# A change to a kernel

A Trainium2 kernel in raw Bass. Each change is traced through the code before it is run; then its result is given, and at the end why.

## The inputs

From the reference program:

~~~python
D_MODEL = 1024
BATCH = 1
SEQ = 256
DEPTH = 2
HEAD_DIM = 64
ROT_DIM = HEAD_DIM // 4
ROPE_THETA = 500000.0
NORM_EPS = 1e-6
Q_BLOCK = 128
D_FF = 2816
NEG_INF = -1e30
A_GROUPS = 4
A_CHUNK = 128
A_WIDTH = A_GROUPS * HEAD_DIM
B_HEADS = 12
B_KV_HEADS = 3
B_WIDTH = B_HEADS * HEAD_DIM
B_KV_WIDTH = B_KV_HEADS * HEAD_DIM
CMP_LEN = 32
CMP_STRIDE = 16
CMP_HIDDEN = 256
SLC_BLOCK = 64
SLC_TOPN = 8
WINDOW = 512
N_BRANCH = 3
FORCE_SCORE = 1e4
C_HEADS = 8
C_WIDTH = C_HEADS * HEAD_DIM
IDX_HEADS = 4
IDX_DIM = 32
IDX_ROT = IDX_DIM // 4
DSA_TOPK = 256
D_HEADS = 8
D_WIDTH = D_HEADS * HEAD_DIM
MOBA_BLOCK = 256
MOBA_TOPK = 3
EVEN_SPLITS = (2 * A_WIDTH, B_WIDTH) + (B_KV_WIDTH,) * 6 + (B_HEADS * N_BRANCH,)
ODD_SPLITS = (C_WIDTH, HEAD_DIM, HEAD_DIM, IDX_HEADS * IDX_DIM, IDX_DIM, IDX_HEADS, D_WIDTH, D_WIDTH, D_WIDTH)
EVEN_IN = sum(EVEN_SPLITS)
ODD_IN = sum(ODD_SPLITS)
MIX_OUT = A_WIDTH + B_WIDTH
N_EVEN = (DEPTH + 1) // 2
N_ODD = DEPTH // 2
DEPTH_2 = 1
def setup_inputs(seed=0):
    out = dict(first_inputs(seed))
    for name, value in second_inputs(seed + 1).items():
        if name != "x":
            out[name + "_2"] = value
    return out
def setup_inputs(seed=0):
    import zlib
    import numpy as np
    out = dict(_drawn_inputs(seed))
    spreads = {}
    factors = {'ev_cmp_pos_k': 4.312,
     'g_mix_2': 3.409,
     'w1_2': 3.445,
     'w2_2': 3.109,
     'a0_2': 3.999,
     'k_k_2': 62.1,
     'k_a_2': 2.902,
     'lnx_g_2': 58.16,
     'lnx_b_2': 40.218,
     'b_rgate_2': 34.49,
     'b_igate_2': 18.587,
     'g_ffn_2': 2.749,
     'b_rg_2': 6.04,
     'b_re_2': 27.786,
     'g_final_2': 28.014,
     'conv_b_2': 7.695,
     'b_ada_f_2': 3.105}
    for name, (base, spread) in spreads.items():
        noise = np.random.default_rng([zlib.crc32(name.encode()), seed]).standard_normal(out[name].shape)
        drawn = base * np.exp(spread * noise) if base else spread * noise
        out[name] = jnp.asarray(drawn.astype(out[name].dtype))
    for name, factor in factors.items():
        out[name] = (out[name] * factor).astype(out[name].dtype)
    return out
~~~

## The kernel

This version passes the check below. Parts that the changes do not touch are left out, as marked.

~~~python
from contextlib import ExitStack
import numpy as np
import concourse.bass as bass
from concourse import mybir
ALU = mybir.AluOpType
ACT = mybir.ActivationFunctionType
F32 = mybir.dt.float32
F32R = mybir.dt.float32r
I32 = mybir.dt.int32
U32 = mybir.dt.uint32
AX = mybir.AxisListType
P = 128
T = 256
D = 1024
NEG = -1e30
RING = 4
SLOT = 2048
def ada_at(tag, u):
    return tag in ("f1_0", "f2_0", "f1_1", "f2_1") and (4 if tag == "f1_0" else 0) < u < 10
SPLIT_TAGS = {a + b for a in ("f1_0", "f2_0", "f1_1", "f2_1") for b in "gud"} | {"evin", "evout", "odin", "odout", "win2", "wout2"}
NAR = 29984
SRING = 5
N_EXP = 32
PAIRS = N_EXP // 2
# ... lines 25 to 31 stand in the diff
def expert_loads():
    o = []
    for i in range(NR + 1):
        for x in range(2):
            if i < NR:
                o.extend([(i, x, j) for j in tiles(i)])
        if i:
            o.extend([(i - 1, 2, j) for j in tiles(i - 1)])
    return o
def slot_order():
    o = []
    ada = [0]
    def units(tag, n):
        for u in range(n):
            o.extend([(tag + "g", u), (tag + "u", u), (tag + "d", u)])
            if ada_at(tag, u) and ada[0] < 32:
                o.append(("ada", ada[0]))
                ada[0] += 1
    units("f1_0", 11)
    o.extend([("evin", g, a) for g in range(5) for a in range(2)])
    o.extend([("cmpk", 0), ("cmpv", 0), ("cmpk", 1), ("cmpv", 1)])
    o.extend([("evout", g) for g in range(4)])
    units("f2_0", 11)
    units("f1_1", 11)
    o.extend([("odin", g, a) for g in range(5) for a in range(2)])
    o.extend([("odout", g) for g in range(4)])
    units("f2_1", 11)
    assert ada[0] == 32
    o.extend([("win2", g) for g in range(18)])
    o.extend([("pb", g) for g in range(2)] + [("pa", g) for g in range(2)])
    o.extend([("wout2", g) for g in range(4)])
    return o
def weight_rows():
    return slot_order() + [("moe" + x, e) for e in range(N_EXP) for x in "abd"] + [("c", 0)]
COLS = [
# ... lines 67 to 85 left out
COFF, NCOL = offsets(COLS)
KOFF, NCON = offsets(CONSTS)
# ... lines 88 to 121 left out
    def wait_ge(self, sem, value):
        if self.seen.get(id(sem), 0) < value:
            self.seen[id(sem)] = value
            self.eng.wait_ge(sem, value)
# ... lines 126 to 135 left out
SPLIT_NORM = {"f1_0": 0, "nm_0": 1, "f2_0": 2, "f1_1": 3, "nm_1": 4, "f2_1": 5, "mix2": 6}
XRES = {"f1_0": 0, "evout": 4, "f2_0": 8, "f1_1": 12, "odout": 16, "f2_1": 20, "wout2": 24, "moe": 28}
def split_tables(order):
    slots = [i for i, k in enumerate(order) if k[0] in SPLIT_TAGS]
    place, before, user, cyc = [], [], {}, 0
    for i in slots:
        cyc = (cyc + 1) % SRING
        if order[i][0] == "win2" and cyc < 2:
            cyc = 2
        if order[i] == ("odout", 0):
            cyc = 2
        if order[i][0] == "wout2":
            cyc = (2, 3, 0, 1)[order[i][1]]
        place.append(cyc)
        before.append(user.get(cyc))
        user[cyc] = len(place) - 1
    return slots, place, before
def build(nc, W, S, K, XI, POS, OUT):
    with ExitStack() as ctx:
        def sb(name, shape, dt=F32):
            return ctx.enter_context(nc.sbuf_tensor(name, shape, dt))
        def signals(names):
            return [ctx.enter_context(nc.semaphore(n)) for n in names.split()]
        order, rows = slot_order(), weight_rows()
        Z = nc.dram_tensor("slot_rows", (2 * T, D), F32, kind="Internal").ap()
        split_slots, split_place, split_before = split_tables(order)
        at = {order[i]: n for n, i in enumerate(split_slots)}
        ring = sb("ring", [P, RING, SLOT])
        with ExitStack() as c2:
            c2.enter_context(nc.sbuf_tensor("CGAP", [P, COFF["sgu_wT"][0]], F32))
            XW = c2.enter_context(nc.sbuf_tensor("XW", [P, 2, 2048], F32R))
            GT = c2.enter_context(nc.sbuf_tensor("GT", [P, 1024], F32R))
            HID = c2.enter_context(nc.sbuf_tensor("HID", [P, 2, 256], F32))
            c2.enter_context(nc.sbuf_tensor("KGAP", [P, NCOL + KOFF["madd0"][0] - COFF["sgu_wT"][0] - 4096 - 1024 - 512], F32))
            RG = c2.enter_context(nc.sbuf_tensor("RG", [P, NCON - KOFF["madd0"][0] + 2048], F32))
# ... lines 171 to 177 stand in the diff
            SENDS = c2.enter_context(nc.sbuf_tensor("SENDS", [P, 2, 1024], F32))
        cols = sb("cols", [P, NCOL])
        cons = sb("cons", [P, NCON])
        SQ = sb("SQ", [P, 8, T])
        XT = sb("XT", [P, 8, T])
        RS = sb("RS", [P, T])
        pos = sb("pos", [P, 2], I32)
        small = sb("small", [P, 512])
        acc = sb("acc", [P, 2, 256])
        with ExitStack() as c2:
            AR = c2.enter_context(nc.sbuf_tensor("AR", [P, NAR], F32))
        with ExitStack() as c2:
            HH = c2.enter_context(nc.sbuf_tensor("HH", [P, 8, T], F32R))
            HL = c2.enter_context(nc.sbuf_tensor("HL", [P, 8, T], F32R))
            AH = c2.enter_context(nc.sbuf_tensor("AH", [P, 4, T], F32R))
            AL = c2.enter_context(nc.sbuf_tensor("AL", [P, 4, T], F32R))
            AF = c2.enter_context(nc.sbuf_tensor("AF", [P, 4, 2, T], F32))
            c2.enter_context(nc.sbuf_tensor("WGAP", [P, NAR - 8192 - SRING * 4096], F32))
            WH = c2.enter_context(nc.sbuf_tensor("WH", [P, SRING, SLOT], F32R))
            WL = c2.enter_context(nc.sbuf_tensor("WL", [P, SRING, SLOT], F32R))
        with ExitStack() as c2:
            c2.enter_context(nc.sbuf_tensor("OGAP", [P, 5120], F32))
            OH = c2.enter_context(nc.sbuf_tensor("OH", [P, 8, T], F32R))
            OL = c2.enter_context(nc.sbuf_tensor("OL", [P, 8, T], F32R))
        with ExitStack() as c2:
            c2.enter_context(nc.sbuf_tensor("MGAP", [P, NAR - 640], F32))
            MK = c2.enter_context(nc.sbuf_tensor("MK", [P, 640], F32R))
        ps = ctx.enter_context(nc.psum_tensor("ps", [P, 8, 512], F32))
        d_pos, d_x, d_x2, d_ones, d_cons, d_cols, d_mats, d_out = signals("d_pos d_x d_x2 d_ones d_cons d_cols d_mats d_out")
        d_ring = signals("d_ring0 d_ring1 d_ring2 d_ring3")
        (v_own,) = signals("v_own")
        a_wh, v_wl, p_raw = signals("a_wh v_wl p_raw")
        (v_w0,) = signals("v_w0")
        a_sq, p_ss, a_rms, v_xn, a_hh, v_hl, v_eps = signals("a_sq p_ss a_rms v_xn a_hh v_hl v_eps")
        v_sq, v_rs, v_gu = signals("v_sq v_rs v_gu")
        p_gu, a_silu, v_mul, a_ah, v_al, p_dn, p_res, v_x = signals("p_gu a_silu v_mul a_ah v_al p_dn p_res v_x")
# ... lines 214 to 233 left out
        p_sx, p_xt, a_xh, v_xl, p_xs, a_xs, v_xs, a_xw = signals("p_sx p_xt a_xh v_xl p_xs a_xs v_xs a_xw")
        p_th, v_rm, a_os, v_os, p_sc = signals("p_th v_rm a_os v_os p_sc")
        d_wa, d_wb, d_wd = (d_x, d_x2, d_pos), (d_ones, d_cons, d_cols), (d_mats, d_ring[0], d_ring[1])
        d_mgu, d_md, d_sent = signals("d_mgu d_md d_sent")
        d_zero, d_back = d_ring[2], d_ring[3]
# ... lines 239 to 255 left out
        def carve(*segs):
            segs = [list(x) for x in segs]
            def get(n):
                for sg_ in segs:
                    if sg_[1] - sg_[0] >= n:
                        sg_[0] += n
                        return AR[:, sg_[0] - n:sg_[0]]
# ... lines 263 to 271 left out
        def place_read(n):
            k = order[split_slots[n]]
            tag, u = k[0], k[1]
            if tag[:-1] in FFNS:
                f = FFNS.index(tag[:-1])
                if tag[-1] in "gu":
                    return p_gu, 22 * f + 2 * u + 2
# ... lines 279 to 303 left out
        def dve_split_part(v, q, n, c):
# ... lines 305 to 310 left out
            elif n == 0:
# ... lines 312 to 320 left out
        TMP = AR[:, 2048:4096].rearrange("p (k t) -> p k t", k=8)
        DG = AR[:, 6144:6656].rearrange("p (n t) -> p n t", n=4)
# ... lines 323 to 331 left out
        def pe_two_norms(pe, q):
            q.wait_ge(v_mod, 32)
            q.wait_ge(v_sq, 20)
            for k in range(8):
                q.wait_ge(a_sq, 24 + k // 2 + 1)
                for th in range(2):
                    m = pe.matmul(ps[:, 6 + th, 0:2], SQ[:, k, th * 128:(th + 1) * 128], on2[:, k, :], start=k == 0, stop=k == 7)
# ... lines 339 to 348 left out
        def act_two_norms(act, q, x, shift):
            act.activation(warm, epsc, ACT.Sqrt)
            for i in range(4):
                q.wait_ge(*x(i))
                act.activation(SQ[:, 2 * i:2 * i + 2, :], XT[:, 2 * i:2 * i + 2, :], ACT.Square).then_inc(*q.up(a_sq))
# ... lines 354 to 362 left out
            for i in range(4):
                q.wait_ge(v_xn, i + 1)
                for k in (2 * i, 2 * i + 1):
                    ins = act.activation(SQ[:, k, :], SQ[:, k, :], ACT.Identity, bias=shift[:, k:k + 1])
                ins.then_inc(*q.up(a_sh))
                q.wait_ge(a_sh, i + 1)
                act.activation(HH[:, 2 * i:2 * i + 2, :], SQ[:, 2 * i:2 * i + 2, :], ACT.Copy).then_inc(*q.up(a_hh))
# ... lines 370 to 373 left out
        def dve_two_norms(v, q):
# ... lines 375 to 386 left out
            for i in range(5):
                if i < 4:
                    q.wait_ge(a_sq, 28 + i + 1)
                    q.wait_ge(p_row, 1)
                    v.tensor_tensor(SQ[:, 2 * i:2 * i + 2, :], TMP[:, 2 * i:2 * i + 2, :], ps[:, 5, 0:T].unsqueeze(1).broadcast_to([P, 2, T]), ALU.mult).then_inc(*q.up(v_xn))
                if i:
                    j = 2 * i - 2
                    q.wait_ge(a_hh, 4 * SPLIT_NORM["mix2"] + i)
                    v.tensor_tensor(HL[:, j:j + 2, :], SQ[:, j:j + 2, :], HH[:, j:j + 2, :].bitcast(F32), ALU.subtract).then_inc(*q.up(v_hl))
# ... lines 396 to 398 left out
        def pe_last_norm(pe, q):
            q.wait_ge(a_os, SENT + 2 * (NR - SENT))
            q.wait_ge(v_os, SENT + 2 * (NR - SENT))
            for k in range(8):
                q.wait_ge(a_sq, 36 + k // 2 + 1)
                for th in range(2):
                    m = pe.matmul(ps[:, 6 + th, 0:1], SQ[:, k, th * 128:(th + 1) * 128], KC("ones", 0, 1), start=k == 0, stop=k == 7)
# ... lines 406 to 408 left out
        def act_last_norm(act, q, x, gain, shift):
            act.activation(warm, epsc, ACT.Sqrt)
            for i in range(4):
                q.wait_ge(*x(i))
                act.activation(SQ[:, 2 * i:2 * i + 2, :], XT[:, 2 * i:2 * i + 2, :], ACT.Square).then_inc(*q.up(a_sq))
            q.wait_ge(p_ss, 9)
            act.activation(r1, ps[:, 6:8, 0:1].rearrange("p b n -> p (b n)"), ACT.Sqrt, scale=1.0 / D, bias=epsc).then_inc(*q.up(a_rms))
            for i in range(4):
                for k in (2 * i, 2 * i + 1):
                    ins = act.activation(SQ[:, k, :], XT[:, k, :], ACT.Copy, scale=gain[:, k:k + 1])
                ins.then_inc(*q.up(a_sq))
            for i in range(4):
                q.wait_ge(v_xn, 4 + i + 1)
                for k in (2 * i, 2 * i + 1):
                    ins = act.activation(SQ[:, k, :], SQ[:, k, :], ACT.Identity, bias=shift[:, k:k + 1])
                ins.then_inc(*q.up(a_sh))
        def dve_last_norm(v, q):
# ... lines 426 to 429 left out
            for i in range(4):
                q.wait_ge(a_sq, 40 + i + 1)
                q.wait_ge(p_row, 3)
                x = SQ[:, 2 * i:2 * i + 2, :]
# ... lines 434 to 439 left out
        def pe_late_norm(pe, q, tag, columns=False):
            q.wait_ge(*((d_ones, 16) if tag == "f1_0" else (d_cons, 16)))
            q.wait_ge(v_sq, 3 * LATE[tag] + 3)
            if columns:
                for th in range(2):
                    m = pe.matmul(ps[:, 7, th:th + 1], SQ[:, 0, th * 128:th * 128 + 128], KC("ones", 0, 1), start=True, stop=True)
            else:
                m = pe.matmul(ps[:, 7, 0:T], KC("ones"), SQ[:, 0, :], start=True, stop=True)
            m.then_inc(*q.up(p_ss))
        def act_late_norm(act, q, tag, x, gain, before=(), between=(), columns=False):
# ... lines 450 to 457 left out
            for i in range(4):
                act.activation(SQ[:, 2 * i:2 * i + 2, :], XT[:, 2 * i:2 * i + 2, :], ACT.Square).then_inc(*q.up(a_sq))
# ... lines 460 to 468 left out
        def act_first_norm(act, q):
# ... lines 470 to 479 left out
            for i in range(4):
                act.activation(SQ[:, 2 * i:2 * i + 2, :], XT[:, 2 * i:2 * i + 2, :], ACT.Square).then_inc(*q.up(a_sq))
# ... lines 482 to 494 left out
        def dve_late_norm(v, q, tag, before=(), between=(), columns=False):
# ... lines 496 to 498 left out
            for w in (4, 2, 1):
                q.own()
                v.tensor_tensor(SQ[:, 0:w, :], SQ[:, 0:w, :], SQ[:, w:2 * w, :], ALU.add).then_inc(*q.up(v_sq))
# ... lines 502 to 512 left out
        def unit_splits(tag, u, j):
# ... lines 514 to 516 left out
            elif u == 10:
                ns = () if j else (s + 3,) if tag == "f2_1" else (s + 4,)
            elif (tag, u) in ada_of or tag != "f1_0":
# ... lines 520 to 523 left out
        def pe_units(pe, q, tag, gu_bank, out_bank):
# ... lines 525 to 542 left out
            if tag == "f1_0":
# ... lines 544 to 551 left out
                for j in range(2):
# ... lines 553 to 555 left out
                    m.then_inc(*q.up(p_gu))
                down(0, 0)
            for u in range(tag == "f1_0", n):
                g_at, u_at = at[(tag + "g", u)], at[(tag + "u", u)]
                for j in range(2):
# ... lines 561 to 576 left out
                    m.then_inc(*q.up(p_gu))
# ... lines 578 to 617 left out
        def dve_first_unit(v, q):
            for i in range(2):
                q.wait_ge(p_gu, i + 1)
# ... lines 621 to 633 left out
        def dve_units(v, q, tag):
            n, h0, d0 = 11, half0(tag), down0(tag)
            for i in range(2 * (tag == "f1_0"), 2 * n):
# ... lines 637 to 639 left out
                q.wait_ge(p_gu, h0 + i + 1)
# ... lines 641 to 661 left out
        CR = SQ[:, 4:8, :].rearrange("p k t -> p (k t)")
        drop = (SQ[:, 0:4, :].rearrange("p k t -> p (k t)"), AR[:, 8192:9216])
# ... lines 664 to 691 left out
        def dve_tables(v, q):
# ... lines 693 to 707 left out
            c2 = float(np.float32(np.round((2 * np.pi - c1) * 2 ** 20) / 2 ** 20))
            c3 = float(2 * np.pi - c1 - c2)
            for c in (c1, c2, c3):
# ... lines 711 to 853 left out
        SB = SQ[:, :, :].rearrange("p (a b) t -> p a (b t)", a=2)
# ... lines 855 to 1048 left out
        kct = [AR[:, o:o + T] for o in [RB + 18432 + i * T for i in range(5)] + [RB + 9728]]
# ... lines 1050 to 1052 left out
        QN = AR[:, RB + 8192:RB + 9728].rearrange("p (n t) -> p n t", n=12)
# ... lines 1054 to 1056 left out
        eTmp = AR[:, RB + 18432:RB + 19008]
        kv2 = SQ[:, 0:6, :].rearrange("p k t -> p (k t)").rearrange("p (a w h c d) -> p a w h c d", a=2, w=2, h=3, c=2)
# ... lines 1059 to 1400 left out
        oTmp = AR[:, 4096 + 4680:RB]
        IT = SQ[0:64, 0:3, :].rearrange("p k t -> p (k t)").rearrange("p (n t) -> p n t", n=6)
        wk = acc.rearrange("p a n -> p (a n)")[:, 0:384]
        rl = SQ[:, 3:7, :].rearrange("p k t -> p (k t)")
# ... lines 1405 to 1461 left out
        def pe_odd(pe, q):
            q.wait_ge(v_z, 9)
            pe_proj_tile(pe, q, "odin", 8)
            def free(q, i):
# ... lines 1466 to 1469 left out
                elif i == 0:
                    q.wait_ge(v_z, 10)
                elif i == 1:
                    copied(q, 16)
                elif i == 2:
# ... lines 1475 to 1580 left out
        F0 = AR[:, RB + SRING * SLOT:RB + SRING * SLOT + 4096]
# ... lines 1582 to 1596 left out
        CU = SQ[:, 0:4, :]
        PP = xm[:, 4:8, :]
        Rr, Kr, Vr = RKV[:, 0:4, :], RKV[:, 4:8, :], RKV[:, 8:12, :]
        KKn = AR[:, 2048:3072].rearrange("p (c t) -> p c t", c=4)
        PPe, mid, emid = small[:, 472:476], small[:, 476:484].rearrange("p (c j) -> p c j", j=2), small[:, 484:488]
        TM = {nm: x.rearrange("p c t -> p (c t)").rearrange("p (j c t) -> p j c t", j=2, c=4)
              for nm, x in zip("bkav", (LW, xm[:, 0:4, :], xm[:, 4:8, :], SQ[:, 0:4, :]))}
# ... lines 1604 to 1607 left out
        TT2 = [x.rearrange("p c t -> p (c t)").rearrange("p (i t) -> p i t", i=8) for x in (Rr, SQ[:, 4:8, :])]
# ... lines 1609 to 1634 left out
        def pe_win2(pe, q):
            for g in range(18):
# ... lines 1637 to 1640 left out
                elif g - 4 < 8:
# ... lines 1642 to 1700 left out
        def dve_win2(v, q):
            n0 = at[("win2", 0)]
            for g in range(18):
# ... lines 1704 to 1752 left out
                if g == 14:
                    q.own()
                    v.tensor_tensor(DX[:, :, 1:T], SQ[:, :, 0:T - 1], SQ[:, :, 1:T], ALU.subtract).then_inc(*q.up(v_own))
                    v.tensor_scalar(DX[:, :, 0:1], SQ[:, :, 0:1], -1.0, None, ALU.mult).then_inc(*q.up(v_own))
# ... lines 1757 to 1762 left out
        def lora_mix(v, q, n):
            q.own()
            for k in range(8):
                v.scalar_tensor_tensor(out=MIXES[n][:, k, :], in0=DX[:, k, :], scalar=C("mu_wag", 8 * n + k, 8 * n + k + 1), in1=SQ[:, k, :],
# ... lines 1767 to 1787 left out
        def pe_second(pe, q):
# ... lines 1789 to 1821 left out
            for c2, way in ((0, 0), (0, 1), (2, 0), (2, 1)):
                for c in (c2, c2 + 1):
# ... lines 1824 to 2145 left out
                q.wait_ge(a_mh, n + 1)
                v.tensor_tensor(OL[:, c, :], MG[:, c, :], OH[:, c, :].bitcast(F32), ALU.subtract).then_inc(*q.up(v_ml))
                dve_split_part(v, q, 179, n)
        get = carve((8192, RB), (15136, 15648))
        LG = get(2 * 36).rearrange("p (a n) -> p a n", a=2)
        st8 = get(8 * 2).rearrange("p (n a) -> p n a", a=2)
        L8, G8, W8 = [get(16).rearrange("p (a n) -> p a n", a=2) for _ in range(3)]
        le = LG[:, :, 4:36].rearrange("p a (g e) -> p a g e", g=4)
        lg = LG[:, :, 0:4]
        eg = get(8).rearrange("p (a g) -> p a g", a=2)
        gm1 = get(8).rearrange("p (a g) -> p a g", a=2)
        EW = get(80).rearrange("p (a n) -> p a n", a=2)
        EL_ = EW[:, :, 0:32].rearrange("p a (g e) -> p a g e", g=4)
        ELf = EW[:, :, 0:32]
        WKf = get(80).rearrange("p (a n) -> p a n", a=2)
        M8 = get(32).rearrange("p (a n) -> p a n", a=2)
        sel2 = get(64).rearrange("p (a n) -> p a n", a=2)
        CB = get(128)
        PB = get(128).rearrange("p (a n) -> p a n", a=4)
        t1 = get(64).rearrange("p (a n) -> p a n", a=2)
        ne, oe, oc = get(32), get(32), get(32)
        cmp, tmp = [get(256).rearrange("p (k e) -> p k e", k=8) for _ in range(2)]
        fv, fn, fs, fe = [get(8) for _ in range(4)]
        ST, EN = get(40), get(40)
        sid, sok, idv, M, zrow, zno = [get(20) for _ in range(6)]
        zidx = get(20).bitcast(U32)
        ints = get(48).bitcast(I32)
        wrow = get(24)
        wrows = get(24).bitcast(U32)
        warm3 = small[:, 491:492]
        slot1 = RG[:, 0:512]
        moreth = RG[:, 512:768].rearrange("p (k e) -> p k e", k=8)
        experts = RG[:, 768:800]
        kvec = RG[:, 800:808]
        pcol = RG[:, 808:809]
# ... lines 2181 to 2195 stand in the diff
        U0, D0 = 88, 84
        row0 = rows.index(("moea", 0))
        loads = expert_loads()
        zeroed, back = [16 * sum(1 for s in range(len(order)) if s % RING == b) for b in (2, 3)]
        wout_ring = [split_slots[at[("wout2", g)]] for g in range(4)]
        base, end = PB[:, 2, :], PB[:, 3, :]
        def pool_tables(pool, q):
            q.wait_ge(v_ml, 4)
            q.wait_ge(p_raw, 8)
            pool.memset(zeros, 0.0).then_inc(*q.up(g_mr))
            pool.iota(slot1, [[1, 512]], base=1, channel_multiplier=0, allow_small_or_imprecise_dtypes=True)
            pool.iota(moreth, [[1, 8], [0, 32]], base=0, channel_multiplier=0, allow_small_or_imprecise_dtypes=True)
            pool.iota(experts, [[1, 32]], base=0, channel_multiplier=0, allow_small_or_imprecise_dtypes=True)
            pool.iota(kvec, [[1, 8]], base=0, channel_multiplier=0, allow_small_or_imprecise_dtypes=True)
            pool.iota(wrow0, [[0, 8], [128, 3]], base=128 * row0, channel_multiplier=1, allow_small_or_imprecise_dtypes=True)
            pool.iota(pcol, [[0, 1]], base=0, channel_multiplier=1, allow_small_or_imprecise_dtypes=True).then_inc(*q.up(g_mr))
            q.wait_ge(p_pr, 12)
            pool.memset(XS[:, :, 512:576], 0.0).then_inc(*q.up(g_mr))
        shift2 = MOD[:, 24:32]
        wsh = acc.rearrange("p b n -> p (b n)")[:, 0:288].rearrange("p (k n) -> p k n", k=8)
        lgc = acc.rearrange("p b n -> p (b n)")[:, 288:324]
        SX = HID.rearrange("p b n -> p (b n)")
        def dve_shift(v, q):
            v.tensor_tensor(wsh, C("wre").rearrange("p (k n) -> p k n", k=8), shift2.unsqueeze(2).broadcast_to([P, 8, 36]), ALU.mult).then_inc(*q.up(v_lc))
        def pe_shift(pe, q):
            q.wait_ge(v_lc, 1)
            q.wait_ge(v_ml, 4)
            for k in range(8):
                m = pe.matmul(ps[:, 7, 64:100], KC("ones"), wsh[:, k, :], start=k == 0, stop=k == 7)
            m.then_inc(*q.up(p_lc))
        def dve_shift_row(v, q):
            q.wait_ge(p_lc, 1)
            v.tensor_tensor(lgc, ps[:, 7, 64:100], C("bre"), ALU.add).then_inc(*q.up(v_lc))
        def pe_pair(pe, q, p):
            q.wait_ge(a_xg, p + 1)
            q.wait_ge(v_lc, 2)
            q.wait_ge(v_x, 24 + p + 1)
            for th in range(2):
                for k in (2 * p, 2 * p + 1):
                    m = pe.matmul(ps[:, 4 + th, 0:36], SQ[:, k, th * 128:(th + 1) * 128], C("wre", 36 * k, 36 * k + 36), start=k == 0, stop=k == 7)
# ... lines 2236 to 2245 left out
        def pe_turn_pair(pe, q, p):
            for th in range(2):
                for kk in range(2):
                    w = 2 * th + kk
                    m = pe.transpose(ps[:, p, w * 128:(w + 1) * 128], SQ[:, 2 * p + kk, th * 128:(th + 1) * 128], ident)
            m.then_inc(*q.up(p_xt))
        def act_pair(act, q, p):
            q.wait_ge(*xr("wout2")(p))
            for k in (2 * p, 2 * p + 1):
                ins = act.activation(SQ[:, k, :], XT[:, k, :], ACT.Copy, scale=gm[:, 8 + k:9 + k])
# ... lines 2256 to 2259 left out
        def pe_routing(pe, q):
# ... lines 2261 to 2281 left out
            for k in range(8):
                if k == 6:
                    q.wait_ge(a_xs, 1)
                elif k == 7:
# ... lines 2286 to 2294 left out
        def pe_rows(pe, q):
            for n, dg in enumerate((SD, CD)):
                q.wait_ge(v_mr, 9 + n)
                pe.matmul(ps[:, n, :], KC("ones"), dg.rearrange("p s a n -> p (s a n)"), start=True, stop=True).then_inc(*q.up(p_mr))
        def act_routing(act, q):
# ... lines 2300 to 2303 left out
            for n in range(4):
                g, th = divmod(n, 2)
                q.wait_ge(p_xt, 2 * g + 2)
# ... lines 2307 to 2322 left out
        def dve_routing(v, q):
# ... lines 2324 to 2346 left out
                ins = v.max(M8[:, a, 0:8], EW[:, a, :])
            ins.then_inc(*q.up(v_own))
            q.own()
            v.tensor_copy(M8[:, :, 8:10], M8[:, :, 0:2]).then_inc(*q.up(v_own))
            q.own()
            for a in range(2):
                ins = v.match_replace(WKf[:, a, :], M8[:, a, 8:16], EW[:, a, :], -3e38)
            ins.then_inc(*q.up(v_own))
            q.own()
            v.tensor_scalar(sel2, WKf[:, :, 0:32], -2e38, None, ALU.is_lt).then_inc(*q.up(v_mr))
            for n in range(4):
                g, th = divmod(n, 2)
                q.wait_ge(a_xh, 2 * g + 2)
                lo_, hi_ = [XK[:, h, th, g * 512:g * 512 + 512].rearrange("p (b n) -> p b n", b=2) for h in (1, 0)]
                v.scalar_tensor_tensor(out=lo_, in0=ps[:, 2 * g:2 * g + 2, th * 256:th * 256 + 256], scalar=RC[:, th:th + 1], in1=hi_.bitcast(F32),
                                       op0=ALU.mult, op1=ALU.subtract).then_inc(*q.up(v_xl))
            q.wait_ge(p_mr, 3)
            v.memset(base[:, 0:1], 0.0)
            v.tensor_copy(PB[:, 0:2], ps[:, 6, 128:192].rearrange("p (a n) -> p a n", a=2))
            v.tensor_copy(PB[:, 2:4].rearrange("p a n -> p (a n)")[:, 1:64], ps[:, 6, 193:256]).then_inc(*q.up(v_mr))
            q.own()
            v.tensor_tensor(t1, PB[:, 0:2, :], sel2, ALU.mult).then_inc(*q.up(v_own))
            q.own()
            v.tensor_reduce(st8[:, 4, :], t1, AX.X, ALU.max).then_inc(*q.up(v_own))
            v.tensor_reduce(st8[:, 5, :], t1, AX.X, ALU.add).then_inc(*q.up(v_own))
            q.own()
            v.tensor_tensor(st8[:, 5, :], st8[:, 5, :], st8[:, 4, :], ALU.subtract).then_inc(*q.up(v_own))
            q.own()
            q.wait_ge(g_mr, 2)
            for a in range(2):
                v.tensor_scalar(g0[:, a, :], slot1, st8[:, 5, a:a + 1], None, ALU.is_equal).then_inc(*q.up(v_own))
                q.own()
                v.scalar_tensor_tensor(out=Gv[:, a, :], in0=slot1, scalar=st8[:, 4, a:a + 1], in1=g0[:, a, :], op0=ALU.is_equal, op1=ALU.add).then_inc(*q.up(v_mr))
            v.tensor_copy(ints[:, 0:32], base).then_inc(*q.up(v_mr))
# ... lines 2381 to 2387 stand in the diff
                v.tensor_scalar(XS[:, k, 0:512], ps[:, XS_BANKS[k], :], shift2[:, k:k + 1], None, ALU.add).then_inc(*q.up(v_xs))
            sorted_odd(1)
            v.tensor_tensor(t1, t1, st8[:, 4, :].unsqueeze(2).broadcast_to([P, 2, 32]), ALU.is_equal).then_inc(*q.up(v_own))
            sorted_odd(3)
            q.wait_ge(a_mr, 2)
            v.tensor_reduce(st8[:, 1, :], eg, AX.X, ALU.add).then_inc(*q.up(v_own))
            q.own()
            v.reciprocal(st8[:, 1, :], st8[:, 1, :]).then_inc(*q.up(v_own))
            q.wait_ge(a_mr, 3)
            v.tensor_tensor(ELf, ELf, sel2, ALU.mult).then_inc(*q.up(v_own))
            sorted_odd(5)
            q.own()
            v.tensor_reduce(st8[:, 2, :], ELf, AX.X, ALU.add).then_inc(*q.up(v_own))
            q.own()
            v.reciprocal(st8[:, 2, :], st8[:, 2, :]).then_inc(*q.up(v_own))
            q.own()
            v.tensor_tensor(st8[:, 2, :], st8[:, 2, :], st8[:, 1, :], ALU.mult).then_inc(*q.up(v_own))
            q.own()
            v.tensor_tensor(ELf, ELf, st8[:, 2, :].unsqueeze(2).broadcast_to([P, 2, 32]), ALU.mult).then_inc(*q.up(v_own))
            sorted_odd(7)
            q.own()
            v.tensor_tensor(t1, t1, ELf, ALU.mult).then_inc(*q.up(v_own))
            q.own()
            v.tensor_reduce(st8[:, 6, :], t1, AX.X, ALU.add).then_inc(*q.up(v_own))
            v.tensor_tensor(ELf, ELf, t1, ALU.subtract).then_inc(*q.up(v_own))
            q.own()
            v.tensor_reduce(st8[:, 7, :], ELf, AX.X, ALU.add).then_inc(*q.up(v_own))
            q.own()
            v.tensor_tensor(CD, ident.unsqueeze(1).unsqueeze(1).broadcast_to([P, 2, 2, 128]), st8[:, 6:8, :].unsqueeze(3).broadcast_to([P, 2, 2, 128]), ALU.mult).then_inc(*q.up(v_mr))
            dve_more(v, q)
        def dve_more(v, q):
            v.tensor_tensor(ne, end, base, ALU.subtract).then_inc(*q.up(v_own))
            v.tensor_copy(ST[:, 0:32], base).then_inc(*q.up(v_own))
            v.tensor_copy(EN[:, 0:32], end).then_inc(*q.up(v_own))
# ... lines 2422 to 2426 left out
            q.own()
            v.tensor_tensor_scan(oc, KC("ones", 0, 32), oe, 0.0, ALU.mult, ALU.add).then_inc(*q.up(v_own))
            q.own()
            v.tensor_tensor(cmp, moreth, oc.unsqueeze(1).broadcast_to([P, 8, 32]), ALU.is_ge).then_inc(*q.up(v_own))
            q.own()
            v.tensor_reduce(fv, cmp, AX.X, ALU.add).then_inc(*q.up(v_own))
            v.tensor_tensor(tmp, cmp, oe.unsqueeze(1).broadcast_to([P, 8, 32]), ALU.mult).then_inc(*q.up(v_own))
            q.own()
            v.tensor_scalar(ints[:, 40:48], fv, float(N_EXP - 1), None, ALU.min).then_inc(*q.up(v_own))
            v.tensor_reduce(fs, tmp, AX.X, ALU.add).then_inc(*q.up(v_own))
            v.tensor_tensor(cmp, cmp, ne.unsqueeze(1).broadcast_to([P, 8, 32]), ALU.mult).then_inc(*q.up(v_own))
            q.own()
            v.tensor_reduce(fn, cmp, AX.X, ALU.add).then_inc(*q.up(v_own))
            v.tensor_tensor(fs, kvec, fs, ALU.subtract).then_inc(*q.up(v_own))
            v.tensor_tensor(tmp, experts.unsqueeze(1).broadcast_to([P, 8, 32]), fv.unsqueeze(2).broadcast_to([P, 8, 32]), ALU.is_equal).then_inc(*q.up(v_own))
            q.own()
            v.scalar_tensor_tensor(out=fs, in0=fs, scalar=64.0, in1=fn, op0=ALU.mult, op1=ALU.add).then_inc(*q.up(v_own))
            v.tensor_tensor(tmp, tmp, end.unsqueeze(1).broadcast_to([P, 8, 32]), ALU.mult).then_inc(*q.up(v_own))
            q.own()
            v.tensor_scalar(ST[:, 32:40], fs, 64.0, 512.0, ALU.add, ALU.min).then_inc(*q.up(v_own))
            v.tensor_reduce(EN[:, 32:40], tmp, AX.X, ALU.add).then_inc(*q.up(v_own))
            q.own()
            v.scalar_tensor_tensor(out=wrow.rearrange("p (k x) -> p k x", x=3), in0=fv.unsqueeze(2).broadcast_to([P, 8, 3]), scalar=384.0, in1=wrow0,
                                   op0=ALU.mult, op1=ALU.add).then_inc(*q.up(v_own))
            q.own()
            v.tensor_copy(wrows, wrow).then_inc(*q.up(v_own))
            v.tensor_copy(ints[:, 32:40], ST[:, 32:40]).then_inc(*q.up(v_mr))
            for h in range(2):
                s = slice(64 * h, 64 * h + 64)
                st, en = [x[s].rearrange("p (r j) -> p r j", j=2)[:, :, h] for x in (ST, EN)]
                v.tensor_scalar(sid[s], st, 64.0 * h, pcol[s], ALU.subtract, ALU.add).then_inc(*q.up(v_own))
                q.own()
                v.tensor_tensor(sok[s], sid[s], en, ALU.is_lt).then_inc(*q.up(v_own))
                q.own()
                v.scalar_tensor_tensor(out=idv[s], in0=sid[s], scalar=1.0, in1=sok[s], op0=ALU.add, op1=ALU.mult).then_inc(*q.up(v_own))
# ... lines 2462 to 2467 stand in the diff
            return AR[:, o:o + SLOT]
        def landed(i, x):
            sem = (d_wa, d_wb, d_wd)[x][i % 3]
            before = 16 * ((sum(1 for s in range(len(order)) if s % RING == d_ring.index(sem))) if sem in d_ring else 1)
            if ROUNDS[i] >= PAIRS:
                more = 16 * sum(len(tiles(u)) for u in range(i + 1) if ROUNDS[u] >= PAIRS)
                return (d_md, more) if x == 2 else (d_mgu, 2 * more)
            return sem, before + 16 * sum(2 for u in range(i % 3, i + 1, 3) if ROUNDS[u] < PAIRS)
        def read(i, x):
            return (p_dn, D0 + 2 * i + 2) if x == 2 else (p_gu, U0 + 2 * i + x + 1)
        def place_free(q, m):
            if m >= WSLOTS:
# ... lines 2480 to 2485 stand in the diff
                q.wait_ge(p_raw, 8)
                if m >= 3:
                    q.wait_ge(v_ml, 4)
        def weights(q, i, x):
            q.wait_ge(*landed(i, x))
            return [place(loads.index((i, x, j))) for j in tiles(i)]
        def act_tokens(act, q, i, k0, k1):
            r = ROUNDS[i]
            if i == 0:
                q.wait_ge(a_xs, k1 // 2)
                q.wait_ge(v_xs, k1 // 2)
            elif i >= 2:
                q.wait_ge(p_gu, U0 + 2 * (i - 2) + 2)
            q.wait_ge(v_mr, 7 if r < PAIRS else 11)
            q.wait_ge(g_mr, 3)
            for j in tiles(i):
                s = act.value_load(ints[0:1, 2 * r + j:2 * r + j + 1], min_val=0, max_val=512)
                ins = act.activation(XWR[i % 2][:, k0:k1, 64 * j:64 * j + 64], XS[:, k0:k1, bass.ds(s, 64)], ACT.Copy)
            ins.then_inc(*q.up(a_xw))
        def pe_gate_up(pe, q, i, half):
            if half == 0:
                if i == 0:
                    q.wait_ge(a_xs, 4)
                elif i == 1:
                    q.wait_ge(v_xs, 4)
                else:
                    q.wait_ge(v_mul, U0 + i - 1)
            q.wait_ge(a_xw, i + 2 if i else half + 1)
            w = weights(q, i, half)
            for k in range(4 * half, 4 * half + 4):
                for j in tiles(i):
                    m = pe.matmul(ps[64 * j:64 * j + 64, 4 + i % 2, :], XWR[i % 2][:, k, 64 * j:64 * j + 64], w[j][:, (k % 4) * 512:(k % 4) * 512 + 512],
                                  start=k == 0, stop=k == 7, skip_group_check=True)
            m.then_inc(*q.up(p_gu))
        def out_read(q, i, n):
            if i < SENT:
                q.wait_ge((a_os, v_os)[n], i + 1)
            else:
                q.wait_ge(a_os, SENT + 2 * (i - SENT) + n + 1)
                q.wait_ge(v_os, SENT + 2 * (i - SENT) + n + 1)
        def turned(i):
            return 4 if i == NR - 1 else 6
        def pe_turn_hidden(pe, q, i):
            q.wait_ge(v_mul, U0 + i + 1)
# ... lines 2530 to 2534 left out
        def pe_down(pe, q, i):
            q.wait_ge(a_ah, U0 + i + 1)
# ... lines 2537 to 2545 left out
        def pe_back(pe, q, i):
            q.wait_ge(v_rm, SENT + 2 * (i - SENT) + 1)
            q.wait_ge(a_mr, 5)
            for c in range(8):
                for h in range(2):
                    q.wait_ge((a_os, v_os)[h], SENT + 2 * (i - SENT) + c // 4 + 1)
                    m = pe.matmul(half_bank(0, c), OHL[:, h, c * 128:(c + 1) * 128], RT[:, i % 2, :], start=i == SENT and h == 0 and c % 2 == 0,
# ... lines 2553 to 2557 left out
        def pe_tokens(pe, q):
            for a in range(2):
                q.wait_ge(v_mr, 12 + a)
                for c in range(8):
                    pe.matmul(half_bank(0, c)[:, 128 * a:128 * a + 128], ZB[0][:, a, c * 128:(c + 1) * 128], ident, start=False, stop=False, skip_group_check=True)
        def pe_experts(pe, q):
# ... lines 2564 to 2566 left out
            for i in range(1, NR):
                pe_gate_up(pe, q, i, 0)
                pe_turn_hidden(pe, q, i - 1)
                if i - 2 >= SENT:
# ... lines 2571 to 2578 left out
        def act_expert_out(act, q, i):
            if i < SENT:
# ... lines 2581 to 2586 left out
            q.wait_ge(v_rm, SENT + 2 * (i - SENT) + 2)
            if i == SENT:
                q.wait_ge(d_sent, 16 * SENT)
            else:
                q.wait_ge(p_sc, i - SENT)
# ... lines 2592 to 2594 left out
        def act_experts(act, q):
            for i in range(NR + 2):
# ... lines 2597 to 2606 left out
                if i < NR:
                    q.wait_ge(p_gu, U0 + 2 * i + 2)
# ... lines 2609 to 2611 left out
                if i == NR:
                    for a in range(2):
                        q.wait_ge(d_back, back + 32)
                        act.activation(ZB[0][:, a, :], ZB[0][:, a, :], ACT.Copy, scale=st8[:, 6, a:a + 1]).then_inc(*q.up(a_mr))
                if i == 0:
                    q.wait_ge(d_zero, zeroed + 16)
                    for n, x in enumerate((S12, C12)):
                        q.wait_ge(p_mr, 4 + n)
                        act.activation(x, ps[:, n, :], ACT.Copy).then_inc(*q.up(a_mr))
        def dve_expert_out(v, q, i):
            if i < SENT:
# ... lines 2623 to 2628 left out
            for n in range(2):
                q.wait_ge(a_os, SENT + 2 * (i - SENT) + n + 1)
# ... lines 2631 to 2633 left out
        def dve_round(v, q, i):
# ... lines 2635 to 2637 left out
            v.tensor_scalar(EQ, S12, idv[:, r:r + 1], None, ALU.is_equal).then_inc(*q.up(v_own))
            q.own()
            if i < SENT:
                v.tensor_tensor_reduce(out=EQ, in0=EQ, in1=slot1, scale=1.0, scalar=0.0, op0=ALU.mult, op1=ALU.add, accum_out=zrow[:, i:i + 1]).then_inc(*q.up(v_own))
                q.own()
                v.tensor_scalar(zno[:, i:i + 1], zrow[:, i:i + 1], 0.0, 4096.0, ALU.is_equal, ALU.mult).then_inc(*q.up(v_own))
                q.own()
                v.scalar_tensor_tensor(out=zidx[:, i:i + 1], in0=zno[:, i:i + 1], scalar=-1.0, in1=zrow[:, i:i + 1], op0=ALU.add, op1=ALU.add).then_inc(*q.up(v_rm))
                return
            if i >= SENT + 2:
                q.wait_ge(p_sc, i - SENT - 1)
            v.tensor_tensor(RT[:, i % 2, :], EQ[:, 0:256], EQ[:, 256:512], ALU.add).then_inc(*q.up(v_rm))
            q.wait_ge(a_mr, 5)
            q.own()
            v.tensor_tensor_reduce(out=EQ, in0=EQ, in1=C12, scale=1.0, scalar=0.0, op0=ALU.mult, op1=ALU.add, accum_out=M[:, r:r + 1]).then_inc(*q.up(v_rm))
        def dve_experts(v, q):
            for i in range(NR + 2):
                if i >= 2:
                    dve_expert_out(v, q, i - 2)
                if i == NR:
                    for a in range(2):
                        q.wait_ge(a_mr, 6 + a)
                        v.scalar_tensor_tensor(out=ZB[0][:, a, :], in0=ZB[1][:, a, :], scalar=st8[:, 7, a:a + 1], in1=ZB[0][:, a, :], op0=ALU.mult, op1=ALU.add).then_inc(*q.up(v_mr))
                if i == 0:
                    q.wait_ge(a_silu, U0 + 1)
                    v.tensor_tensor(HID[:, 0, :], HID[:, 0, :], ps[:, 4, 256:512], ALU.mult).then_inc(*q.up(v_mul))
                    dve_round(v, q, 0)
                elif i < NR:
                    dve_round(v, q, i)
                    q.wait_ge(a_silu, U0 + i + 1)
                    v.tensor_tensor(HID[:, i % 2, :], HID[:, i % 2, :], ps[:, 4 + i % 2, 256:512], ALU.mult).then_inc(*q.up(v_mul))
        def sync_experts(sp_, q):
            for m, (i, x, j) in enumerate(loads):
                r = ROUNDS[i]
                if r < PAIRS:
                    place_free(q, m)
                    if i >= 3:
                        q.wait_ge(*read(i - 3, x))
                    sp_.dma_start(place(m), W[row0 + 3 * (2 * r + j) + x]).then_inc((d_wa, d_wb, d_wd)[x][i % 3], 16)
# ... lines 2677 to 2683 stand in the diff
        def pool_experts(pool, q):
            q.wait_ge(v_mr, 11)
            for t in range(NR + 1):
                if 2 <= t < SENT + 2:
                    i = t - 2
                    q.wait_ge(v_rm, i + 1)
                    q.wait_ge(a_os, i + 1)
                    q.wait_ge(v_os, i + 1)
                    if i:
                        q.wait_ge(d_sent, 16 * i)
                    else:
                        q.wait_ge(d_zero, zeroed + 16)
                    pool.indirect_dma_start(Z, bass.IndirectOffsetOnAxis(zidx[:, i:i + 1], 0), SENDS[:, i % 2, :], None,
                                            bounds_check=2 * T - 1, oob_is_err=False).then_inc(d_sent, 16)
                for m, (i, x, j) in enumerate(loads):
                    k = 2 * (ROUNDS[i] - PAIRS) + j
                    if k >= 0 and loads[m - WSLOTS][0] + (loads[m - WSLOTS][1] == 2) == t:
                        place_free(q, m)
                        pool.indirect_dma_start(place(m), None, W.rearrange("r p n -> (r p) n"), bass.IndirectOffsetOnAxis(wrows[:, 3 * k + x:3 * k + x + 1], 0),
                                                bounds_check=len(rows) * P - 1, oob_is_err=False).then_inc(d_md if x == 2 else d_mgu, 16)
        def xr(tag):
            return lambda i: (v_x, XRES[tag] + i + 1)
        def tail(tag):
            s = at[(tag + "d", 10)]
            return (s + 3,) if tag == "f2_0" else (s + 3, s + 4, s + 5)
        def none(b):
            return ()
        def tensor_program(pe):
            q = Line(pe)
            pe_units(pe, q, "f1_0", none, none)
            q.wait_ge(v_mod, 5)
            pe_proj_tok(pe, q, "evin", lambda b: [xr("f1_0")(b)], pe_even_early(pe, q), 10)
            pe_even(pe, q)
            pe_proj_out(pe, q, 0, eO, (v_fin, 6))
# ... lines 2718 to 2772 left out
        def vector_program(v):
# ... lines 2774 to 2779 left out
            for w in (4, 2, 1):
                q.own()
                v.tensor_tensor(SQ[:, 0:w, :], SQ[:, 0:w, :], SQ[:, w:2 * w, :], ALU.add).then_inc(*q.up(v_sq))
# ... lines 2783 to 2854 left out
        def sync_program(sp_):
# ... lines 2856 to 2867 left out
            for n in range(4):
                q.wait_ge(a_sh, 4 + n + 1)
                sp_.dma_start(OUT[:, 2 * n:2 * n + 2, :], SQ[:, 2 * n:2 * n + 2, :]).then_inc(d_out, 16)
            q.wait_ge(d_out, 128)
        block = ctx.enter_context(nc.Block())
# ... lines 2873 to 2877 left out
def pack_weights(i):
# ... lines 2879 to 2918 left out
    for gi in range(m.shape[1] // 256):
        out[("ada", gi)] = m[:, 256 * gi:256 * gi + 256].T.reshape(2, P, D).transpose(1, 0, 2).reshape(P, SLOT)
    out[("c", 0)] = np.concatenate([np.broadcast_to(i["c_2"][0].reshape(1, D), (P, D)), np.zeros((P, SLOT - D), np.float32)], 1)
# ... lines 2922 to 2924 left out
    for e in range(N_EXP):
        gu = np.stack([i["w1e_2"][0][e].reshape(8, P, 256), i["w3e_2"][0][e].reshape(8, P, 256)], 2).reshape(8, P, 512)
        for x, k in (("a", 0), ("b", 4)):
            out[("moe" + x, e)] = gu[k:k + 4].transpose(1, 0, 2).reshape(P, SLOT)
        out[("moed", e)] = kcols(i["w2e_2"][0][e])
    rows = weight_rows()
    W = np.empty((len(rows), P, SLOT), np.float32)
# ... lines 2932 to 2996 left out
~~~

## The check

Each version is built for the chip and then run in the instruction-level simulator with its race detector on. The run must end, and the outputs must be finite and agree with the reference within bounds. A version can fail by a data race, a semaphore race, a deadlock, NaN or inf, wrong values, a read of memory that it has not written, or a refusal by the build. The simulator fills memory that was never written with NaN and refuses most reads of bytes that still belong to an earlier tile.

## Change 1, to the kernel above

~~~diff
--- before.py
+++ after.py
@@ -25,7 +25,7 @@
 MORE = 7
 ROUNDS = (0, 1, 2, 3, 16, 4, 5, 6, 17, 7, 8, 9, 18, 10, 11, 12, 19, 13, 14, 15)
 NR = len(ROUNDS)
-WSLOTS = 15
+WSLOTS = 16
 SENT = 17
 def tiles(i):
     return (0, 1) if ROUNDS[i] != 19 else (0,)
@@ -171,7 +171,7 @@
         with ExitStack() as c2:
             c2.enter_context(nc.sbuf_tensor("CGAP2", [P, COFF["sgu_wT"][0]], F32))
             XWR1 = c2.enter_context(nc.sbuf_tensor("XWR1", [P, 8, 128], F32))
-            c2.enter_context(nc.sbuf_tensor("XGAP", [P, 1024], F32))
+            XREST = c2.enter_context(nc.sbuf_tensor("XREST", [P, 1024], F32))
             OHL = c2.enter_context(nc.sbuf_tensor("OHL", [P, 2, 1024], F32R))
         with ExitStack() as c2:
             c2.enter_context(nc.sbuf_tensor("CGAP3", [P, COFF["sgu_wT"][0] + 2048], F32))
@@ -2181,15 +2181,15 @@
         wrow0 = RG[:, 812:836].rearrange("p (k x) -> p k x", x=3)
         g0 = RG[:, 1024:2048].rearrange("p (a n) -> p a n", a=2)
         S12 = RG[:, 2048:2560]
-        C12 = RG[:, 2560:3072]
-        EQ = RG[:, 3072:3584]
-        SD = RG[:, 3584:4096].rearrange("p (s a n) -> p s a n", s=2, a=2)
-        CD = RG[:, 4096:4608].rearrange("p (s a n) -> p s a n", s=2, a=2)
+        C12 = XREST[:, 0:512]
+        EQ = RG[:, 1024:1536]
+        SD = S12.rearrange("p (s a n) -> p s a n", s=2, a=2)
+        CD = C12.rearrange("p (s a n) -> p s a n", s=2, a=2)
         Gv = GT.rearrange("p (a n) -> p a n", a=2)
         RT = GT.rearrange("p (b n) -> p b n", b=4)
         XK = XW.rearrange("p h (a d) -> p h a d", a=2)
         XS = AR[:, RB:RB + 8 * 576].rearrange("p (k s) -> p k s", k=8)
-        ZB = [AR[:, o:o + SLOT].rearrange("p (a d) -> p a d", a=2) for o in (4096, 6144)]
+        ZB = [AR[:, o:o + SLOT].rearrange("p (a d) -> p a d", a=2) for o in (23840, 25888)]
         zeros = S12
         XWR = (AR[:, 14112:15136].rearrange("p (k s) -> p k s", k=8), XWR1)
         HT = acc.rearrange("p b (c s) -> p b c s", c=2)
@@ -2381,7 +2381,7 @@
             v.tensor_tensor(ELf, ELf, M8[:, :, 0:1].broadcast_to([P, 2, 32]), ALU.subtract).then_inc(*q.up(v_own))
             q.own()
             v.tensor_scalar(ELf, ELf, -200.0, None, ALU.max).then_inc(*q.up(v_mr))
-            q.wait_ge(p_xt, 4)
+            q.wait_ge(d_zero, zeroed + 16)
             v.tensor_tensor(SD, ident.unsqueeze(1).unsqueeze(1).broadcast_to([P, 2, 2, 128]), st8[:, 4:6, :].unsqueeze(3).broadcast_to([P, 2, 2, 128]), ALU.mult).then_inc(*q.up(v_mr))
             def sorted_odd(k):
                 q.wait_ge(p_xs, k + 1)
@@ -2462,6 +2462,8 @@
             q.own()
         def place(m):
             s = m % WSLOTS
+            if s == 15:
+                return SQ[:, :, :].rearrange("p k t -> p (k t)")
             if s in (2, 5, 6, 7):
                 return ring[:, wout_ring[(2, 5, 6, 7).index(s)] % RING, :]
             o = {0: 17696, 1: 27936, 3: 0, 4: 2048, 8: 23840, 9: 25888, 10: 15648, 11: 19744, 12: 21792, 13: 4096, 14: 6144}[s]
@@ -2480,6 +2482,8 @@
                 q.wait_ge(*read(*loads[m - WSLOTS][:2]))
             elif m in (2, 5, 6, 7):
                 q.wait_ge(v_wl, at[("wout2", (2, 5, 6, 7).index(m))] + 1)
+            elif m == 15:
+                q.wait_ge(p_xt, 4)
             elif m >= 8:
                 q.wait_ge(p_pr, (9, 10, 10, 11, 12, 12, 12)[m - 8])
             else:
@@ -2677,7 +2681,7 @@
                 if m == 4:
                     q.wait_ge(g_mr, 1)
                     sp_.dma_start(Z.rearrange("(p a) (b d) -> p (a b) d", p=P, b=2), zeros.unsqueeze(1).broadcast_to([P, 8, 512])).then_inc(d_zero, 16)
-            q.wait_ge(p_gu, U0 + 2 * (SENT + 1) + 1)
+            q.wait_ge(p_gu, U0 + 2 * (SENT + 1) + 2)
             q.wait_ge(d_sent, 16 * SENT)
             for c in range(2):
                 sp_.dma_start(ZB[c], Z[c * T:(c + 1) * T].rearrange("(a p) d -> p a d", a=2)).then_inc(d_back, 16)
~~~

### Trace

1. The hunks, in diff order.
 - `WSLOTS` 15 to 16, in `place`, `place_free` and `pool_experts`.
 - `XGAP` becomes the named tensor `XREST`, 1024 columns between `XWR1` and `OHL`.
 - `C12` moves to `XREST[:, 0:512]`, `EQ` to `RG[:, 1024:1536]`, `SD` onto `S12`, `CD` onto `C12`.
 - `ZB` moves from 4096/6144 to 23840/25888.
 - Vector's wait before `SD` changes from `p_xt` 4 to `d_zero` at `zeroed + 16`.
 - `place` gives slot 15 as the whole of `SQ`.
 - `place_free` gates m = 15 by `p_xt` 4.
 - The sync queue's wait before the read-back rises by one, to `U0 + 38`.

2. Where does `RG` lie? It skips `CGAP`+4096+1024+512+`KGAP`, which sums to NCOL + KOFF["madd0"], so it starts inside `cons` and runs about 2048 floats past its end. `SQ` follows `cons` and is 8*256 = 2048 floats, so `RG` ends about with `SQ`. The old `CD` ended at 4608, so the `cons` tail is at least 2560 floats. `S12` (2048:2560) and the new `EQ` therefore lie below `SQ`. With a tail of exactly 2560, the old `C12`, `EQ`, `SD` and `CD` filled `SQ`. After the change no printed routing scratch is in it.

3. Load numbering. `expert_loads` gives round i (up to 15) gate/up m = 6i-2..6i+1, then down of i-1 at 6i+2, 6i+3. Round 16 (`ROUNDS` 19) has one tile: gate/up 94 and 95, down(15) 96, 97. Round 17 is 98..101, down(16) 102. Round 18 is 103..106, down(17) 107, 108. Round 19 is 109..112, down(18) 113, 114, down(19) 115, 116.

4. First use of slot 15: m = 15 is (1,2,1). The readers of `SQ` in routing are the `pe_pair` matmuls and the `pe_turn_pair` transposes. Does `p_xt` 4 cover both? `pe_turn_pair` increments once per pair. It has no wait of its own for the ACT write of `SQ`, while `pe_pair` waits on `a_xg`, so the pair's matmuls should stand first. The Trainium skill's TensorE page says matmuls start and complete in program order, so the fourth increment covers the earlier reads. The calls' order and lines 2256 to 2281 are left out. `SX` is `HID`, not `SQ`, so the printed names show no other reader.

5. Last use of slot 15: m = 15, 31, 47, 63, 79, 95, 111, the last being (19,1,0). `act_last_norm` writes `SQ` only after `xr("moe")`, that is `v_x` 29 and up, the residual of the expert result. That needs the products of round 19, whose gate/up read precedes them on TensorE. `pe_last_norm` comes later still. Closed, apart from omitted residual lines.

6. Slot reuse, first trip: m = 16 waits read(0,0), m = 22 waits read(1,1), m = 24 waits read(0,2). Middle trip i = 8: m = 46 frees after (5,1,0), m = 48 after (4,2,0), down m = 56 after (7,0,0). Last: m = 116 waits load 100, (17,1,0). Each awaited read precedes the need for the new tile, so no cycle appears on the sync queue.

7. Pool triggers. Round 4: loads[6..9] give t = 1; its down, m = 32, 33, gives (3,0), t = 3. Round 8: t = 5, down t = 7. Round 12: t = 9, down t = 11. Round 16: m = 94, 95 over loads 78, 79 = (13,1), t = 13; m = 102 over load 86 = (13,2,0), t = 14. At t the scatter first waits for outputs of round t-2, which precede every one of these rounds. No load is lost, since t never exceeds 20, and none hangs.

8. Can `d_mgu` or `d_md` counts mix? Round 8's gate/up is issued only after read(5,1), by when TensorE has passed round 4's waits. Its down is issued after read(7,0), past down(4). Round 12's down follows read(11,0), past down(8). Round 16's follow (13,1) and (13,2), past round 12's waits. The sync family still waits `read(i - 3, x)` per semaphore. Closed.

9. `ZB` now sits on slots 8 and 9. Their final loads are m = 104 (18,0,1) and m = 105 (18,1,0). 120 and 121 exceed the list's 117. The later of the two is read by half 1 of round 18, which increments `p_gu` to U0 + 38. The new wait is U0 + 2*18 + 2 = U0 + 38. The old bases are slots 13 and 14, which now hold m = 109 and 110 for round 19, so the move is needed. Neither range meets `XS` (9504..14112) or `XWR[0]` (14112..15136). Closed.

10. `SD` on `zeros`. The zeroing DMA reads `S12`; Vector now waits for its completion, `zeroed + 16`, before writing `SD`. Could that wait never be met? The DMA is issued after m = 4 and needs `p_raw` 8, `v_ml` 4, one `v_wl` of wout2 and `g_mr` 1. The first memset of `pool_tables` needs `v_ml` 4 and `p_raw` 8. None comes from a Vector instruction after `SD`. The full count of a DMA semaphore means completion, as the Trainium skill's DMA page states. Was the dropped `p_xt` 4 needed for `SD`? No: it bears only on a destination in `SQ`, which `SD` has left.

11. `S12` written over `SD`: ACT waits `p_mr` 4, the completion of the row matmul that read `SD`. `C12` over `CD` waits `p_mr` 5 likewise. Closed by `q.wait_ge(p_mr, 4 + n)`.

12. `CD` in `XREST`: `XWR1` takes XW columns 0..1023, `XREST` 1024..2047, `OHL` and `SENDS` 2048..4095. `XREST` is thus the high half `XK[:, 0, 1, :]`, read by the sorting matmuls. Does `CD` come after them all? `sorted_odd(7)` waits `p_xs` 8 before the `CD` write on Vector, and the low-part reads of the same bytes preceded those matmuls. `SENDS` and `OHL` stay outside, so `C12` survives to round 19.

13. `EQ` over `g0`: `g0` is read only by Vector's `Gv` instruction, which increments `v_mr`. The later chain ends in `dve_round`; waits on TensorE results that consumed `Gv` (`p_xs`) lie between. `slot1`, `experts`, `pcol` and `wrow0` lie below 836, clear of 1024. Closed.

14. Operand form: `SQ` flattened is [128, 2048] F32, contiguous, the same shape and dtype as a `ring` row; the indirect DMA and the matmul slices take it unchanged. `XREST` replaces a gap of equal size, so space does not grow.

15. Weighing. No printed line gives a fault. The riskiest access is the m = 15 DMA into `SQ`, closed by `q.wait_ge(p_xt, 4)` if no omitted routing line reads `SQ` later. The second is the `ZB` read-back, closed by `U0 + 38`. The forecast is a pass.

Verdict before the run: it passes the check (chance of passing: 85 in 100).

### Result

The version passed the check. It also gave the right result on a Trainium2 chip.

## Why change 1 passed

A near version failed with a data race:

~~~text
RaceCondition: Single-core race (core 0)
WRITE(AR) without proper synchronization with prior op READ(AR) which is PE instruction #10300, but this WRITE is only synchronized with PE instructions through #10281. The current op is SDMA packets on HWDGE queue of SP (qSPDynamicHW) engines 0,1,2,3,4,5,6,7,8,9,10,11,12,13,14,15 (#326 on engine 0).
Prior Instruction I-11238 :  PE Matmult wait:S[d_x2]>=176 out=[dt.float32@ps_set+2560:[[4096, 64], [1, 512]]] in=[dt.float32@AR_set+4096:[[29984, 128], [1, 512]], dt.float32@XWR1_set:[[1024, 128], [1, 64]]] start_tensor_calc=True stop_tensor_calc=False tile_size=(128, 64) tile_position=(0, 0) 
[cut]
~~~

From that version to this one:

~~~diff
--- before.py
+++ after.py
@@ -2190,5 +2190,5 @@
         XK = XW.rearrange("p h (a d) -> p h a d", a=2)
         XS = AR[:, RB:RB + 8 * 576].rearrange("p (k s) -> p k s", k=8)
-        ZB = [AR[:, o:o + SLOT].rearrange("p (a d) -> p a d", a=2) for o in (4096, 6144)]
+        ZB = [AR[:, o:o + SLOT].rearrange("p (a d) -> p a d", a=2) for o in (23840, 25888)]
         zeros = S12
         XWR = (AR[:, 14112:15136].rearrange("p (k s) -> p k s", k=8), XWR1)
@@ -2682,5 +2682,5 @@
                     q.wait_ge(g_mr, 1)
                     sp_.dma_start(Z.rearrange("(p a) (b d) -> p (a b) d", p=P, b=2), zeros.unsqueeze(1).broadcast_to([P, 8, 512])).then_inc(d_zero, 16)
-            q.wait_ge(p_gu, U0 + 2 * (SENT + 1) + 1)
+            q.wait_ge(p_gu, U0 + 2 * (SENT + 1) + 2)
             q.wait_ge(d_sent, 16 * SENT)
             for c in range(2):
~~~

The weak point is the read-back into `ZB`, which reuses weight slots while the last rounds still run. With `WSLOTS = 16`, slot 13 (4096) last takes m = 109 and slot 14 (6144) m = 110, both gate/up tiles of round 19, read by its half 0. The near version kept `ZB` there and waited only for `U0 + 37`, the first half of round 18.

Its message fits: the prior read is a Matmult on `AR` at 4096 with `XWR1` (odd round) and `S[d_x2]>=176`. `landed(19, 0)` gives 16 + 16·2·5 = 176 on `d_wa[1]`, which is `d_x2`. The write is an SP-queue DMA, synchronized with PE only through #10281, before #10300; it is likely the first `ZB` load.

Here `ZB` sits at 23840 and 25888, slots 8 and 9. Their last loads are m = 104, (18, 0, 1), and m = 105, (18, 1, 0). Both reads are over by the end of half 1 of round 18, whose `p_gu` value is `U0 + 2 * (SENT + 1) + 2`, or U0 + 38, exactly the new wait. The rule, from code and message: a DMA may overwrite a weight slot that only matmuls read only after a wait covering its last reader.

The trace in hindsight. The forecast was right. Step 9 decided it: it recounted both slot pairs and said the move was needed. Step 3 is false at one end: "gate/up m = 6i-2..6i+1" for every round up to 15 gives -2..1 at i = 0, where the loads are 0..3; its later numbers hold. Steps 4 and 5 rested on left-out call order and residual lines. The 9504 in step 9 needs `RB`, which is not printed. The run shows no race over `SQ` as slot 15, over `CD` in `XREST` or over `SD` on `zeros`; the chip result was right too. The near version's fault is absent here.

To carry over. When the number of rotating weight slots changes, recompute which load last occupies every slot that a later buffer aliases, and match the reuse wait to that load's last reader.
